# A change to a kernel

A Trainium2 kernel in Tile. Each change is traced through the code before it is run; then its result is given, and at the end why.

## The inputs

From the reference program:

~~~python
D_MODEL = 1024
BATCH = 1
SEQ = 1024
DEPTH = 1
DEC_BATCH = 1
DEC_SEQ = 32
PAST_LEN = 512
CHUNK = 64
D_MIX = D_MODEL
D_CONV = D_MIX // 2
D_RET = D_MIX - D_CONV
N_RET_HEADS = 4
HEAD_DIM = D_RET // N_RET_HEADS
CONV_WIDTH = 31
D_FF = 2816
ROPE_THETA = 10000.0
EPS = 1e-6
D_IN = 2 * D_CONV + 4 * D_RET
kernel_name = "hybrid_conformer_retention_stream_step"
_first_inputs = setup_inputs
_narrow_inputs = setup_inputs
~~~

The reference program's inputs, by name, type and shape:

~~~text
x_prompt: float32 [1, 1024, 1024]
x_sample: float32 [1, 32, 1024]
state_conv: float32 [1, 1, 30, 512]
state_ret: float32 [1, 1, 4, 128, 128]
ffn1_norm_pre: float32 [1, 1024]
ffn1_w_gate: float32 [1, 1024, 2816]
ffn1_w_up: float32 [1, 1024, 2816]
ffn1_w_down: float32 [1, 2816, 1024]
ffn1_norm_post: float32 [1, 1024]
mix_norm_pre: float32 [1, 1024]
w_in: float32 [1, 1024, 3072]
conv_w: float32 [1, 31, 512]
conv_b: float32 [1, 512]
conv_ln_g: float32 [1, 512]
conv_ln_b: float32 [1, 512]
ret_gn_g: float32 [1, 512]
w_out: float32 [1, 1024, 1024]
mix_norm_post: float32 [1, 1024]
ffn2_norm_pre: float32 [1, 1024]
ffn2_w_gate: float32 [1, 1024, 2816]
ffn2_w_up: float32 [1, 1024, 2816]
ffn2_w_down: float32 [1, 2816, 1024]
ffn2_norm_post: float32 [1, 1024]
~~~

## The kernel

This version passes the check below.

~~~python
import heapq
from contextlib import ExitStack
import numpy as np
import concourse.bass as bass
import concourse.tile as tile
from concourse import mybir
from concourse._compat import with_exitstack
F32 = mybir.dt.float32
F32R = mybir.dt.float32r
AF = mybir.ActivationFunctionType
ALU = mybir.AluOpType
P = 128
D = 1024
KD = D // P
FF = 2816
NF = FF // P
NP = NF // 2
TS = 32
TP = 1024
T = TS + TP
PAST = 512
Q = 264
HT = 2 * Q
GAP = 30
NCV = 4
CW = 31
H = 4
EPS = 1e-6
GAMMA = [1.0 - 2.0 ** (-5 - h) for h in range(H)]
NG, GW = 6, 88
RCH = [[(0, TS), (32, 124), (156, 124), (280, 124), (404, 124)],
       [(0, 106), (106, 106), (212, 106), (318, 105), (423, 105)]]
DBLK = [(0, 1), (1, 2), (3, 2), (5, 2), (7, 4)]
VEC = {}
_o = 0
for _n, _w in (("f1pre", 8), ("f1post", 8), ("mpre", 8), ("mpost", 8), ("f2pre", 8), ("f2post", 8),
               ("cw", NCV * CW), ("cb", NCV), ("lg", NCV), ("lb", NCV), ("gn", H), ("zc", H), ("ex", H)):
    VEC[_n] = _o
    _o += _w
NVEC = _o
WBUFS = 7
FBUFS = 4
TAP_STEP = 1.0
RET_DELAY = (6.0, 11.0, 4.0, 5.0)
SPREAD = 5.0
NORM_DELAY = (2.0, 3.0)
BEGIN_DELAY = 14.0
SPILL_STEP = (1.4, 2.8, 5.6, 9.0)
POST_STEP = 3.0
MAKE_STEP = (4.5, 9.0)
KEEP_DELAY = 5.0
NEXT_DELAY = (16.0, 3.0)
MM_US = 0.124
@with_exitstack
def layer_kernel(ctx: ExitStack, tc: tile.TileContext, a: dict, o: dict):
    nc = tc.nc
    PS = bass.MemoryType.PSUM
    cst = ctx.enter_context(tc.tile_pool(name="cst", bufs=1))
    tp = ctx.enter_context(tc.tile_pool(name="tp", bufs=8))
    wp = ctx.enter_context(tc.tile_pool(name="wp", bufs=WBUFS))
    fp = ctx.enter_context(tc.tile_pool(name="fp", bufs=FBUFS))
    sml = ctx.enter_context(tc.tile_pool(name="sml", bufs=2))
    psm = ctx.enter_context(tc.tile_pool(name="psm", bufs=1, space=PS))
    pss = ctx.enter_context(tc.tile_pool(name="pss", bufs=2, space=PS))
    drm = ctx.enter_context(tc.tile_pool(name="drm", bufs=1, space=bass.MemoryType.DRAM))
    vec = cst.tile([P, NVEC], F32, name="vec")
    idn = cst.tile([P, P], F32, name="idn")
    one = cst.tile([P, P], F32, name="one")
    msk = cst.tile([P, P], F32, name="msk")
    mhalf = cst.tile([P, 8], F32, name="mhalf")
    uid = [0]
    def nm(s):
        uid[0] += 1
        return f"{s}_{uid[0]}"
    now = [0.0]
    pend = []
    def at(t, fn):
        uid[0] += 1
        heapq.heappush(pend, (t, uid[0], fn))
    def later(dt, fn):
        at(now[0] + dt, fn)
    def advance(dt):
        now[0] += dt
        while pend and pend[0][0] <= now[0]:
            heapq.heappop(pend)[2]()
    def held(ins):
        if last_mm:
            tc.add_manual_dep(ins.ins, last_mm[0], mybir.DependencyInfo(
                mybir.DependencyClass.NoSync, mybir.DependencyReason.SCHED_ONLY), reason="load")
    def load(out, in_):
        held(nc.sync.dma_start(out=out, in_=in_))
    last_mm = []
    def step():
        t, _, fn = heapq.heappop(pend)
        now[0] = max(now[0], t)
        fn()
    def flush():
        while pend:
            step()
    def col(name, i):
        return vec[:, VEC[name] + i:VEC[name] + i + 1]
    def ftile(s):
        return fp.tile([P, 8, Q], F32, name=nm(s), tag="f")
    def gtile(s):
        return fp.tile([P, 8, Q], F32, name=nm(s), tag="g", bufs=2)
    def flat(x):
        return x.rearrange("p s c -> p (s c)")
    def stt(n, s, tag="st"):
        return pss.tile([P, 512], F32, name=nm(s), tag=tag)[:, :n]
    def split(x, n, dve):
        hi = wp.tile([P, 4 * P], F32R, name=nm("whi"), tag="wh")[:, :n]
        lo = wp.tile([P, 4 * P], F32R, name=nm("wlo"), tag="wl")[:, :n]
        nc.scalar.activation(hi, x[:, :n], AF.Copy)
        (nc.vector if dve else nc.gpsimd).tensor_tensor(lo, x[:, :n], hi, ALU.subtract)
        return hi, lo
    def raw():
        return wp.tile([P, 4 * P], F32, name=nm("raw"), tag="raw", bufs=5)
    def fetch(t, src, i, nk):
        nc.sync.dma_start(out=t.rearrange("p (k c) -> p k c", k=nk), in_=src[:, i])
    def prep(src, nk, kind, dve_lo, late):
        ws = []
        def seven():
            n = nk * P
            w, keep = src if isinstance(src, tuple) else (src, None)
            a11, a12, a21, a22, s2 = (raw()[:, :n] for _ in range(5))
            for t, i in ((a11, 0), (a21, 1), (a22, 2), (a12, 3)):
                fetch(t, w, i, nk)
            yield
            s1 = wp.tile([P, 4 * P], F32, name=nm("s1"), tag="s1", bufs=1)[:, :n]
            v = nc.vector
            v.tensor_tensor(s1, a21, a22, ALU.add)
            v.tensor_tensor(s2, s1, a11, ALU.subtract)
            v.tensor_tensor(a21, a11, a21, ALU.subtract)
            yield
            for p, x in enumerate((a11, s1, a12, s2, a12, a22, a21)):
                if p == 4:
                    v.tensor_tensor(a12, a12, s2, ALU.subtract)
                if keep and p in (0, 2, 5):
                    pair = []
                    for from_, t in zip(keep, ("wh", "wl")):
                        y = wp.tile([P, 4 * P], F32R, name=nm("w" + t), tag=t)
                        load(y.bitcast(F32), from_[:, (0, None, 1, None, None, 3)[p]])
                        pair.append(y)
                    ws.append(tuple(pair))
                else:
                    ws.append(split(x, n, p in dve_lo))
                yield
        def packed():
            n = nk * P
            per = 4 // nk
            r = [raw() for _ in range((6 + per) // per)]
            a11, s1, a12, s2, s4, a22, s3 = (r[p // per][:, p % per * n:p % per * n + n] for p in range(7))
            for t, i in ((a11, 0), (s3, 1), (a22, 2), (a12, 3)):
                fetch(t, src, i, nk)
            yield
            v = nc.vector
            v.tensor_tensor(s1, s3, a22, ALU.add)
            v.tensor_tensor(s2, s1, a11, ALU.subtract)
            v.tensor_tensor(s4, a12, s2, ALU.subtract)
            v.tensor_tensor(s3, a11, s3, ALU.subtract)
            yield
            for p, x in enumerate(r):
                m = min(per, 7 - p * per) * n
                hi, lo = split(x, m, p in dve_lo)
                ws.extend((hi[:, o:o + n], lo[:, o:o + n]) for o in range(0, m, n))
                yield
        def plain():
            n = nk * P
            w, kept = src if isinstance(src, tuple) else (src, ())
            t = []
            def get():
                t.append(raw()[:, :n])
                fetch(t[-1], w, (0, 3, 1, 2)[len(t) - 1], nk)
            for p in range(3 if late else 4):
                get()
            yield
            yield
            for p in range(4):
                if len(t) == p:
                    get()
                pair = split(t[p], n, p in dve_lo)
                ws.append(pair)
                for to, x in zip(kept, pair):
                    later(KEEP_DELAY, lambda to=to, x=x, p=p: nc.sync.dma_start(out=to[:, p], in_=x.bitcast(F32)))
                yield
        def ready_made():
            for p in range(4):
                tags = ("wh", "wl") if p < 3 else ("raw", "raw")
                pair = []
                for x, t in zip(src, tags):
                    w = wp.tile([P, 4 * P], F32R, name=nm("w" + t), tag=t, **({"bufs": 5} if t == "raw" else {}))
                    load(w.bitcast(F32), x[:, p])
                    pair.append(w)
                ws.append(tuple(pair))
            yield
        return ws, {"seven": seven, "packed": packed, "plain": plain, "made": ready_made}[kind]()
    made_w, to_make = {}, []
    def kept(name):
        made_w[name] = tuple(drm.tile([P, 4, 4 * P], F32, name=nm("wm")) for _ in range(2))
        return made_w[name]
    def make_later(name, src):
        hi, lo = kept(name)
        to_make.extend((src, hi, lo, q) for q in (0, 1))
    def unit_once(name, src, visit):
        if name in made_w:
            unit(made_w[name], 4, [visit], kind="made")
        else:
            unit((src, kept(name)), 4, [visit], kind="plain")
    def make_weights(dt):
        if to_make:
            later(dt, lambda x=to_make.pop(0): make_pair(*x))
    def make_pair(src, hi, lo, q):
        n = 4 * P
        g = flat(fp.tile([P, 8, Q], F32R, name=nm("mk"), tag="g", bufs=2))
        x, h = g[:, 0:2 * n], g[:, 2 * n:4 * n]
        for i, b in enumerate(((0, 3), (1, 2))[q]):
            load(x[:, i * n:(i + 1) * n].bitcast(F32).rearrange("p (k c) -> p k c", k=4), src[:, b])
        def split2():
            nc.scalar.activation(h, x.bitcast(F32), AF.Copy)
            nc.gpsimd.tensor_tensor(x, x.bitcast(F32), h, ALU.subtract)
        def store():
            for to, v in ((hi, h), (lo, x)):
                nc.sync.dma_start(out=to[:, 2 * q:2 * q + 2], in_=v.bitcast(F32).rearrange("p (a c) -> p a c", a=2))
        later(MAKE_STEP[0], split2)
        later(MAKE_STEP[1], store)
    PART = ((0, 0), (1, 0), (0, 1), (1, 1), (0, 2), (1, 3), (1, 2))
    def differences(b, d):
        v = nc.vector
        v.tensor_tensor(d[:, 0], b[:, 3], b[:, 0], ALU.subtract)
        v.tensor_tensor(d[:, 1], b[:, 2], d[:, 0], ALU.subtract)
        v.tensor_tensor(d[:, 2], b[:, 2], b[:, 3], ALU.subtract)
        v.tensor_tensor(d[:, 3], b[:, 1], d[:, 1], ALU.subtract)
    def ttiles():
        return [tp.tile([P, n, Q], F32R, name=nm(t), tag=t) for t, n in (("tah", 3), ("tal", 3), ("tbh", 4), ("tbl", 4))]
    def seven(t):
        return [(t[2 * a][:, i], t[2 * a + 1][:, i]) for a, i in PART]
    def tbuild(b, d, dst, j, kp):
        t = ttiles()
        nc.scalar.activation(t[0], b[:, 0:3], AF.Copy)
        nc.vector.tensor_tensor(t[1], b[:, 0:3], t[0], ALU.subtract)
        def rest():
            differences(b, d)
            nc.scalar.activation(t[2], d, AF.Copy)
            nc.vector.tensor_tensor(t[3], d, t[2], ALU.subtract)
            dst[j][kp] = seven(t)
        return t, rest
    def tplain(b, dst, j, kp):
        hi = tp.tile([P, 4, Q], F32R, name=nm("tbh"), tag="tbh")
        lo = tp.tile([P, 4, Q], F32R, name=nm("tbl"), tag="tbl")
        nc.scalar.activation(hi, b, AF.Copy)
        nc.vector.tensor_tensor(lo, b, hi, ALU.subtract)
        dst[j][kp] = four(hi, lo)
    def four(hi, lo):
        return [(hi[:, i], lo[:, i]) for i in (0, 3, 1, 2)]
    def pieces(f):
        return f[:, 0:4:3], f[:, 1:3]
    def bank(s, bufs):
        return psm.tile([P, 512], F32, name=nm(s), tag=s, bufs=bufs)[:, :Q]
    def ready(tj, nk):
        while len(tj) < nk or None in [tj.get(k) for k in range(nk)]:
            step()
    def visit_plain(ws, tj, nk, evict, after, between, early=False):
        blocks = [(m, s) for m in (0, 1) for s in (0, 1)]
        def part(m, s, k, ps):
            w = slice(k * P, (k + 1) * P)
            for i in (0, 1):
                (wh, wl), (xh, xl) = ws[2 * m + i], tj[k][2 * i + s]
                for n, (l, r) in enumerate(((wh, xh), (wh, xl), (wl, xh))):
                    mm = nc.tensor.matmul(ps, l[:, w], r, start=k == 0 and i == 0 and n == 0,
                                          stop=k == nk - 1 and i == 1 and n == 2)
            last_mm[:] = [mm.ins.name]
            advance(6 * MM_US)
        def out(m, s):
            return bank(*(("px", 2) if s == 0 else ("py", 1) if m else ("pz", 1)))
        if early:
            ps = {}
            for k in range(nk):
                while k not in tj:
                    step()
                for b in blocks:
                    if k == 0:
                        ps[b] = out(*b)
                    part(*b, k, ps[b])
                between()
            for b in blocks:
                evict(*b, ps[b])
        else:
            ready(tj, nk)
            for b in blocks:
                ps = out(*b)
                for k in range(nk):
                    part(*b, k, ps)
                between()
                evict(*b, ps)
        after()
    def visit(ws, tj, nk, dst, acc, after, between):
        ready(tj, nk)
        def first(to, ps):
            if acc:
                nc.vector.tensor_tensor(to, to, ps, ALU.add)
            else:
                nc.scalar.activation(to, ps, AF.Copy)
        def add(to, ps):
            nc.vector.tensor_tensor(to, to, ps, ALU.add)
        def product(p, ps, start):
            for k in range(nk):
                w = slice(k * P, (k + 1) * P)
                (wh, wl), (xh, xl) = ws[p], tj[k][p]
                for i, (l, r) in enumerate(((wh, xh), (wh, xl), (wl, xh))):
                    mm = nc.tensor.matmul(ps, l[:, w], r, start=start and k == 0 and i == 0,
                                          stop=k == nk - 1 and i == 2, skip_group_check=True)
                last_mm[:] = [mm.ins.name]
                advance(3 * MM_US)
            between()
        x = bank("px", 2)
        product(0, x, True)
        first(dst[0], x)
        z = bank("pz", 1)
        product(1, z, True)
        first(dst[3], z)
        y = bank("py", 1)
        product(2, y, True)
        add(dst[0], y)
        product(3, x, False)
        first(dst[1], x)
        product(4, z, False)
        add(dst[1], z)
        y = bank("py", 1)
        product(5, y, True)
        first(dst[2], y)
        product(6, x, False)
        add(dst[3], x)
        add(dst[2], x)
        after()
    program = []
    def unit(src, nk, visits, dve_lo=(), kind="seven"):
        program.append((src, nk, visits, dve_lo, kind))
    trickle = []
    def run(opening):
        made = [prep(s, nk, kind, dl, n > 0 and program[n - 1][4] == "made") for n, (s, nk, _, dl, kind) in enumerate(program)]
        made.append(([], iter(())))
        next(made[0][1])
        opening()
        for _ in made[0][1]:
            pass
        next(made[1][1])
        for n, (src, nk, visits, _, kind) in enumerate(program):
            ws = made[n][0]
            nxt = made[n + 1][1]
            each = 4 if kind in ("plain", "made") else 7
            total = each * len(visits)
            if n + 1 < len(program):
                nkind = program[n + 1][4]
                pieces_ = {"seven": 7, "packed": (7 * program[n + 1][1] + 3) // 4, "plain": 4, "made": 1}[nkind]
                if nkind == kind == "seven":
                    plan = [max(0, total - 8 - (total > 7) * 3)] + [total - 7 + i for i in range(7)]
                else:
                    plan = [0] + [total - 1 - (pieces_ - 1 - i) * max(1, min(2, (total - 1) // pieces_)) for i in range(pieces_)]
            else:
                plan = []
            count = [0]
            def between():
                i = count[0]
                count[0] += 1
                for _ in range(plan.count(i)):
                    next(nxt, None)
                while trickle and trickle[0][0] <= now[0]:
                    trickle.pop(0)[1]()
            for before, tj, dst, acc, after in visits:
                if before:
                    before()
                if kind in ("plain", "made"):
                    visit_plain(ws, tj, nk, dst, after, between, acc)
                else:
                    visit(ws, tj, nk, dst(), acc, after, between)
            for _ in nxt:
                pass
            if n + 2 < len(program):
                next(made[n + 2][1])
            made[n] = None
    class Norm:
        def __init__(self, n, hold=False):
            self.n, self.got, self.hold = n, 0, hold
        def add(self, x, dt=0.0, sq=None):
            def first(sq=sq):
                if sq is None:
                    sq = fp.tile([P, 4, Q], F32, name=nm("sq"), tag="sq", bufs=1)
                nc.scalar.activation(sq, x, AF.Square)
                a, b = sq[:, 0:4:2], sq[:, 1:4:2]
                if self.got:
                    nc.vector.tensor_tensor(self.ss, self.ss, a, ALU.add)
                    nc.vector.tensor_tensor(self.ss, self.ss, b, ALU.add)
                else:
                    self.ss = fp.tile([P, 2, Q], F32, name=nm("ss"), tag="ss", bufs=2)
                    nc.vector.tensor_tensor(self.ss, a, b, ALU.add)
                self.got += 1
            if dt:
                later(dt, first)
            else:
                first()
        def finish(self, inv, mul, done, dt=NORM_DELAY):
            def first():
                assert self.got == self.n
                sp = stt(8, "sp")
                for g in range(NG):
                    s, c = divmod(g * GW, Q)
                    mm = nc.tensor.matmul(sp[:GW, g:g + 1], self.ss[:, s, c:c + GW], one[:, 0:1], start=True, stop=True)
                    if self.hold:
                        held(mm)
                v = sml.tile([P, 8], F32, name=nm("v"), tag="v")[:GW, :NG]
                r = sml.tile([P, 8], F32, name=nm("r"), tag="r")
                nc.vector.tensor_scalar(v, sp[:GW, :NG], inv / mul ** 2, EPS / mul ** 2, ALU.mult, ALU.add)
                nc.gpsimd.tensor_tensor(r[:GW, :NG], v, mhalf[:GW, :NG], ALU.pow)
                def second():
                    rb = self.ss
                    for s in range(2):
                        bc = stt(Q, "bc", "op")
                        for c in range(Q // GW):
                            g = s * (Q // GW) + c
                            nc.tensor.matmul(bc[:, c * GW:(c + 1) * GW], r[:GW, g:g + 1].to_broadcast([GW, P]), idn[:GW, :GW],
                                             start=True, stop=True)
                        nc.scalar.activation(rb[:, s], bc, AF.Copy)
                    done(rb)
                later(dt[1], second)
            later(dt[0], first)
    def half(j):
        return slice(j * HT, (j + 1) * HT)
    def two(x):
        return x.rearrange("p (s c) -> p s c", s=2)
    def groups(fs):
        return [f[:, 4 * i:4 * i + 4] for f in fs for i in (0, 1)]
    def pre_norm(j, bs, nrm, g, dst, also=None, plain=False, dt=NORM_DELAY, then=lambda: None, slow=False, keep=None):
        def done(rb):
            if keep is not None:
                keep["rb"] = rb
                later(0.1, lambda: go(rb))
            else:
                go(rb)
        def go(rb):
            if also is not None:
                ex = [tp.tile([P, 4, Q], F32R, name=nm("ex"), tag=t) for t in ("tbh", "tbl")]
            rest = []
            def scaled(kp, b):
                for i, x in enumerate(pieces(b)):
                    nc.vector.scalar_tensor_tensor(x, x, col(g, 2 * kp + i), rb, ALU.mult, ALU.mult)
                if plain:
                    tplain(b, dst, j, kp)
            for kp, b in enumerate(bs):
                if slow:
                    later(SPREAD * kp, lambda kp=kp, b=b: scaled(kp, b))
                    continue
                scaled(kp, b)
                if plain:
                    continue
                if kp % 2 == 0:
                    d = gtile("df")
                t, r = tbuild(b, d[:, 4 * (kp % 2):4 * (kp % 2) + 4], dst, j, kp)
                if also is not None:
                    hi, lo = (x[:, kp] for x in ex)
                    nc.scalar.activation(hi, b[:, 3], AF.Copy)
                    nc.vector.tensor_tensor(lo, b[:, 3], hi, ALU.subtract)
                    r11, r21, r22 = ((t[0][:, i], t[1][:, i]) for i in range(3))
                    also[j][kp] = [r11, (hi, lo), r21, r22]
                    rest.append(r)
                else:
                    r()
            for i, r in enumerate(rest):
                if keep is not None:
                    later(11.0 + 3.0 * i, r)
                else:
                    r()
            then()
        nrm.finish(1.0 / D, 1.0, done, dt)
    def residual(j, res):
        xs = []
        for k in range(KD):
            t = "tah" if k % 2 else "tal"
            xs.append(tp.tile([P, 3, Q], F32, name=nm("xs"), tag=t)[:, 0:2])
            load(flat(xs[k]), res[k, :, half(j)])
        return xs
    def post_norm(j, fs, nrm, xs, g, mul, out, gpre, dst, also=None, plain=False, slow=False):
        def done(rb):
            n2 = Norm(4)
            def pair(kp, b):
                for k, y in zip((2 * kp, 2 * kp + 1), pieces(b)):
                    nc.vector.scalar_tensor_tensor(y, y, col(g, k), rb, ALU.mult, ALU.mult)
                    nc.vector.tensor_tensor(y, y, xs[k], ALU.add)
                    nc.sync.dma_start(out=two(out[k, :, half(j)]), in_=y)
                if gpre is not None:
                    n2.add(b, 1.5 if slow else 2.5)
            for kp, b in enumerate(groups(fs)):
                if slow or gpre is not None:
                    later((SPREAD if slow else 2.5) * kp, lambda kp=kp, b=b: pair(kp, b))
                else:
                    pair(kp, b)
            if gpre is not None:
                pre_norm(j, groups(fs), n2, gpre, dst, also if j == 0 else None, plain,
                         (4 * SPREAD, 4.0) if slow else NEXT_DELAY, slow=slow)
        nrm.finish(1.0 / D, mul, done, (4.0, 4.0) if slow else NORM_DELAY)
    def ffn(xt, wgu, wdn, res, gpost, out, gpre, nxt, lead, first, key):
        hth = drm.tile([NP, 2, P, 7, Q], F32, name=nm("hth"))
        htl = drm.tile([NP, 2, P, 7, Q], F32, name=nm("htl"))
        hb = {}
        def up_unit(fp_, j):
            def gate_dst():
                f = hb[fp_, j] = ftile("h")
                return [f[:, i] for i in (0, 3, 1, 2)]
            def gate_after():
                f = hb[fp_, j]
                nc.scalar.activation(f[:, 0:4], f[:, 0:4], AF.Silu)
            def up_dst():
                f = hb[fp_, j]
                return [f[:, i] for i in (4, 7, 5, 6)]
            def up_after():
                f = hb[fp_, j]
                nc.vector.tensor_tensor(f[:, 0:4], f[:, 0:4], f[:, 4:8], ALU.mult)
                spill()
            def spill():
                f = hb.pop((fp_, j))
                raw4 = fp_ >= DBLK[-1][0]
                hi = fp.tile([P, 8, Q], F32R, name=nm("hh"), tag="g", bufs=2)
                lo = fp.tile([P, 8, Q], F32R, name=nm("hl"), tag="g", bufs=2)
                def part(a, b, o):
                    nc.scalar.activation(hi[:, a:b], f[:, a + o:b + o], AF.Copy)
                    nc.vector.tensor_tensor(lo[:, a:b], f[:, a + o:b + o], hi[:, a:b], ALU.subtract)
                def store():
                    n = 4 if raw4 else 7
                    nc.sync.dma_start(out=hth[fp_, j, :, :n], in_=hi[:, :n].bitcast(F32))
                    nc.sync.dma_start(out=htl[fp_, j, :, :n], in_=lo[:, :n].bitcast(F32))
                if raw4:
                    later(SPILL_STEP[0], lambda: part(0, 4, 0))
                    later(SPILL_STEP[2], store)
                    return
                later(SPILL_STEP[0], lambda: part(0, 3, 0))
                later(SPILL_STEP[1], lambda: differences(f[:, 0:4], f[:, 4:8]))
                later(SPILL_STEP[2], lambda: part(3, 7, 1))
                later(SPILL_STEP[3], store)
            def place(m, s):
                return hb[fp_, j][:, ((0, 3), (1, 2))[m][s]]
            def gate_before():
                hb[fp_, j] = ftile("h")
            raw_x = key == 1 and fp_ == 0
            def gate_evict(m, s, ps):
                if raw_x:
                    while "rb" not in un:
                        step()
                    nc.vector.tensor_tensor(place(m, s), ps, un["rb"][:, s], ALU.mult)
                    ps = place(m, s)
                nc.scalar.activation(place(m, s), ps, AF.Silu)
            def up_evict(m, s, ps):
                if raw_x:
                    nc.vector.tensor_tensor(place(m, s), place(m, s), un["rb"][:, s], ALU.mult)
                nc.vector.tensor_tensor(place(m, s), place(m, s), ps, ALU.mult)
            if j == 0 and fp_ < lead:
                x = un if raw_x else first[j]
                return (gate_before, x, gate_evict, fp_ == 0, lambda: None), (None, x, up_evict, False, spill)
            return (None, xt[j], gate_dst, False, gate_after), (None, xt[j], up_dst, False, up_after)
        for j in (0, 1):
            for f in range(lead):
                for i in (0, 1):
                    if j == 0:
                        unit_once((key, f, i), wgu[f, i], up_unit(f, j)[i])
                    else:
                        unit((wgu[f, i], made_w[key, f, i]), 4, [up_unit(f, j)[i]], (4,))
        for f in range(lead, NP):
            vs = [up_unit(f, j) for j in (0, 1)]
            for i in (0, 1):
                v0, v1 = vs[0][i], vs[1][i]
                if f == NP - 1 and i == 1:
                    v1 = (lambda: build(0, 2, 8.0, 0.0), *v1[1:])
                unit(wgu[f, i], 4, [v0, v1])
        ys = [[], []]
        sums = [None, None]
        xs = [None, None]
        def alloc():
            for j in (0, 1):
                ys[j] += [ftile("ys"), ftile("ys")]
        hts = [[{}, {}] for _ in DBLK]
        def load_t(b, j, k):
            kp = DBLK[b][0] + k
            if b == len(DBLK) - 1:
                t = [tp.tile([P, 4, Q], F32R, name=nm(x), tag=x) for x in ("tbh", "tbl")]
                hts[b][j][k] = four(*t)
                parts = [(t[0], hth, slice(0, 4)), (t[1], htl, slice(0, 4))]
            else:
                t = ttiles()
                hts[b][j][k] = seven(t)
                parts = list(zip(t, (hth, htl, hth, htl), (slice(0, 3), slice(0, 3), slice(3, 7), slice(3, 7))))
            return [lambda x=x, n=n, src=src: load(x.bitcast(F32), src[kp, j, :, n]) for x, src, n in parts]
        def build(b, free, us, wait):
            nk = DBLK[b][1]
            todo = [(j, k) for j in (0, 1) for k in range(nk)]
            n = min(free, len(todo))
            for i, (j, k) in enumerate(todo):
                t = now[0] + (us / n * i if i < n else wait)
                parts = 2 if b == len(DBLK) - 1 else 4
                for q in range(parts):
                    def one(q=q, j=j, k=k):
                        if q == 0:
                            got[b, j, k] = load_t(b, j, k)
                        got[b, j, k][q]()
                    trickle.append((t + (us / n / parts * q if i < n else 0.0), one))
        got = {}
        for b, (k0, nk) in enumerate(DBLK):
            last = b == len(DBLK) - 1
            def dn_visit(m, j, before, b=b, last=last):
                def block(i, s):
                    return ys[j][m // 2][:, 4 * (m % 2) + ((0, 3), (1, 2))[i][s]]
                def dst():
                    return [block(i, s) for i in (0, 1) for s in (0, 1)]
                def evict(i, s, ps):
                    nc.vector.tensor_tensor(block(i, s), block(i, s), ps, ALU.add)
                def after():
                    if last:
                        if m == 0:
                            sums[j] = Norm(4)
                            xs[j] = residual(j, res)
                        sums[j].add(ys[j][m // 2][:, 4 * (m % 2):4 * (m % 2) + 4])
                        if m == 3:
                            post_norm(j, ys[j], sums[j], xs[j], gpost, 0.5, out, gpre, nxt, None, True, j == 1 and gpre is not None)
                return (before, hts[b][j], evict if last else dst, not last and b > 0, after)
            def start(b=b, nk=nk):
                if b == 0:
                    alloc()
                if b + 1 < len(DBLK):
                    us = 21 * nk * MM_US
                    build(b + 1, 8 - 2 * nk, max(5 * us, 16.0), 7 * us)
            def make_first():
                for i in range(len(to_make) if key == 1 else 0):
                    make_weights(1.0 + 7.5 * i)
            src = [wdn[m, :, :, k0:k0 + nk] for m in range(4)]
            if last:
                for j in (0, 1):
                    for m in range(4):
                        unit(src[m], nk, [dn_visit(m, j, make_first if m == j == 0 else None)], (), "plain")
            else:
                for m in range(4):
                    unit(src[m], nk, [dn_visit(m, j, start if m == j == 0 else None) for j in (0, 1)], (), "packed")
    def mixer(xt, wt):
        cd = drm.tile([NCV, P, T], F32, name="cd")
        rd = drm.tile([H, P, T], F32, name="rd")
        sd = drm.tile([H, P, P], F32, name="sd")
        cf = {}
        hf = {}
        U0 = 4 * Q
        S = {}
        turn = {}
        def conv_unit(i, j):
            nu = HT + (CW - 1) * (2 - j)
            def before():
                f = cf[i, j] = ftile("cu")
                u = flat(f)[:, U0:U0 + nu]
                if j == 0:
                    load(u[:, 0:CW - 1], a["sconv"][:, i, :])
                    held(nc.gpsimd.memset(u[:, CW - 1 + TS:2 * (CW - 1) + TS], 0.0))
                else:
                    nc.gpsimd.tensor_copy(u[:, 0:CW - 1], cf[i])
            def evict(m, s, ps):
                f = cf[i, j]
                u = flat(f)[:, U0:U0 + nu]
                if m == 0:
                    nc.scalar.activation(f[:, s], ps, AF.Sigmoid)
                else:
                    o0 = (CW - 1) * (2 - j) + s * Q
                    c0 = TS if j == s == 0 else 0
                    nc.vector.tensor_tensor(u[:, o0 + c0:o0 + Q], f[:, s, c0:], ps[:, c0:], ALU.mult)
                    if c0:
                        nc.vector.tensor_tensor(u[:, CW - 1:CW - 1 + TS], f[:, s, :TS], ps[:, :TS], ALU.mult)
            def after():
                f = cf[i, j]
                x = flat(f)
                u = x[:, U0:U0 + nu]
                if j == 0:
                    nc.sync.dma_start(out=o["convs"][:, i, :], in_=u[:, TS:TS + CW - 1])
                    tl = sml.tile([P, CW - 1], F32, name=nm("tl"), tag=f"tl{i}", bufs=1)
                    nc.gpsimd.tensor_copy(tl, u[:, nu - (CW - 1):])
                    cf[i] = tl
                else:
                    nc.sync.dma_start(out=o["convp"][:, i, :], in_=u[:, nu - (CW - 1):])
                m = nu - (CW - 1)
                cc = x[:, 0:m]
                w = VEC["cw"] + i * CW
                taps.append((i, j, u, cc, m, w, 0))
                if len(taps) == 1:
                    at(now[0], lambda: tap(now[0]))
            return (before, xt[j], evict, False, after)
        taps = []
        def tap(t0):
            i, j, u, cc, m, w, t = taps[0]
            if t == 0:
                nc.vector.tensor_scalar(cc, u[:, 0:m], vec[:, w:w + 1], col("cb", i), ALU.mult, ALU.add)
            else:
                nc.vector.scalar_tensor_tensor(cc, u[:, t:t + m], vec[:, w + t:w + t + 1], cc, ALU.mult, ALU.add)
            if t + 1 < CW:
                taps[0] = (i, j, u, cc, m, w, t + 1)
            else:
                taps.pop(0)
                cf.pop((i, j))
                if j == 0:
                    nc.sync.dma_start(out=cd[i, :, 0:TS], in_=cc[:, 0:TS])
                    nc.sync.dma_start(out=cd[i, :, TS:HT], in_=cc[:, TS + GAP:])
                else:
                    nc.sync.dma_start(out=cd[i, :, half(1)], in_=cc)
                done.add(("c", i, j))
                go_on(j)
            if taps:
                at(t0 + TAP_STEP, lambda: tap(t0 + TAP_STEP))
        done = set()
        def go_on(j):
            if ("x", j) not in done:
                return
            if all(("c", i, j) in done for i in range(NCV)) and ("cn", j) not in done:
                done.add(("cn", j))
                jobs.append(lambda: conv_norm(j))
            if all(("r", h, j) in done for h in range(H)) and ("rb", j) not in done:
                done.add(("rb", j))
                jobs.append(lambda: ret_build(j))
            next_job()
        jobs, busy = [], []
        def next_job():
            if jobs and not busy:
                busy.append(1)
                later(0.5, jobs.pop(0))
        def job_done():
            busy.clear()
            next_job()
        def conv_norm(j):
            f = gtile("cn")
            bs = groups([f])
            cs = [x for b in bs for x in pieces(b)]
            for i in range(NCV):
                load(cs[i], two(cd[i, :, half(j)]))
            s = fp.tile([P, 2, Q], F32, name=nm("cs"), tag="ss", bufs=2)
            for i in range(1, NCV):
                nc.vector.tensor_tensor(s, s if i > 1 else cs[0], cs[i], ALU.add)
            def mean():
                for b in range(2):
                    mb = stt(Q, "mb", "op")
                    nc.tensor.matmul(mb, one, s[:, b], start=True, stop=True)
                    for i in range(NCV):
                        nc.vector.scalar_tensor_tensor(cs[i][:, b], mb, -1.0 / (NCV * P), cs[i][:, b], ALU.mult, ALU.add)
                n2 = Norm(2)
                n2.add(bs[0], 3.0)
                n2.add(bs[1], 4.5)
                n2.finish(1.0 / (NCV * P), 1.0, scale, (7.0, 3.0))
            def scale(rb):
                for i in range(NCV):
                    nc.vector.tensor_tensor(cs[i], cs[i], rb, ALU.mult)
                    nc.scalar.activation(cs[i], cs[i], AF.Silu, scale=col("lg", i), bias=col("lb", i))
                    if i % 2:
                        tplain(bs[i // 2], wt, j, i // 2)
                job_done()
            later(5.0, mean)
        def ret_build(j):
            f = gtile("rf")
            for h in range(H):
                load(pieces(f[:, 4 * (h // 2):4 * (h // 2) + 4])[h % 2], two(rd[h, :, half(j)]))
            for i in (0, 1):
                tplain(f[:, 4 * i:4 * i + 4], wt, j, 2 + i)
            job_done()
        def head_unit(h, j):
            def qk_before():
                hf[h, j] = ftile("hd")
                if h == 0:
                    for x, t in (("cos", "tah"), ("sin", "tal")):
                        hf[x] = tp.tile([P, 3, Q], F32, name=nm(x), tag=t)[:, 0:2]
                        load(hf[x], two(a[x][:, half(j)]))
                hf["sw"] = [tp.tile([P, 3, Q], F32, name=nm("sw"), tag=t)[:, 0:2] for t in ("tah", "tal")]
            def qk_evict(m, s, ps):
                sw = hf["sw"][m][:, s]
                nc.scalar.activation(sw[0:64], ps[64:128], AF.Copy)
                nc.scalar.activation(sw[64:128], ps[0:64], AF.Copy)
                nc.vector.tensor_tensor(hf[h, j][:, 2 * m + s], ps, hf["cos"][:, s], ALU.mult)
            def qk_after():
                f = hf[h, j]
                for m, sw in enumerate(hf["sw"]):
                    t = f[:, 2 * m:2 * m + 2]
                    nc.vector.tensor_tensor(sw, sw, hf["sin"], ALU.mult)
                    nc.vector.tensor_tensor(t, t, sw, ALU.add)
            def vg_evict(m, s, ps):
                nc.scalar.activation(hf[h, j][:, 4 + 2 * m + s], ps, AF.Silu if m else AF.Copy)
            def vg_after():
                f = hf[h, j]
                t = {x: flat(f[:, 2 * i:2 * i + 2]) for i, x in enumerate("qkvg")}
                for c, (r0, L) in enumerate(RCH[j]):
                    retain(h, j, c, r0, L, t)
            return (qk_before, xt[j], qk_evict, False, qk_after), (None, xt[j], vg_evict, False, vg_after)
        def retain(h, j, c, r0, L, t):
            smp = j == 0 and c == 0
            rt = RET_DELAY
            q, k, v = (t[x][:, r0:r0 + L] for x in "qkv")
            def first():
                kvs = stt(3 * P, "kvs")
                kp, vp, sp = kvs[:, 0:P], kvs[:, P:2 * P], kvs[:, 2 * P:2 * P + L]
                nc.tensor.transpose(kp[:L], k, idn)
                nc.tensor.transpose(vp[:L], v, idn)
                nc.tensor.matmul(sp[:L], k, q, start=True, stop=True)
                kt = sml.tile([P, P], F32, name=nm("kt"), tag="kt")
                nc.scalar.activation(kt[:L], kp[:L], AF.Copy, scale=float(GAMMA[h] ** L))
                vt = sml.tile([P, P], F32, name=nm("vt"), tag="vt")
                nc.scalar.activation(vt[:L], vp[:L], AF.Copy, scale=vec[:L, VEC["zc"] + h:VEC["zc"] + h + 1])
                sm = sml.tile([P, P], F32, name=nm("sm"), tag="sm")
                nc.vector.tensor_tensor(sm[:L, :L], sp[:L], msk[:L, :L], ALU.mult)
                later(rt[0], lambda: second(kt, vt, sm))
            def second(kt, vt, sm):
                if smp:
                    R = sml.tile([P, P], F32, name=nm("st0"), tag="S", bufs=3)
                    load(R, a["sret"][:, h, :])
                elif j == 1 and c == 0:
                    R = sml.tile([P, P], F32, name=nm("st1"), tag="S", bufs=3)
                    load(R, sd[h])
                else:
                    R = S.get(h)
                uo = stt(2 * P, "uo", "op")
                up, op = uo[:, 0:P], uo[:, P:2 * P]
                nc.tensor.matmul(up, kt[:L], vt[:L], start=True, stop=True)
                nc.tensor.matmul(op[:L], sm[:L, :L], vt[:L], start=True, stop=R is None)
                if R is not None:
                    nc.tensor.matmul(op[:L], q, R, start=False, stop=True)
                Sn = sml.tile([P, P], F32, name=nm("S"), tag="S", bufs=3)
                if R is None:
                    nc.scalar.activation(Sn, up, AF.Copy)
                else:
                    nc.vector.scalar_tensor_tensor(Sn, R, float(GAMMA[h] ** L), up, ALU.mult, ALU.add)
                if smp:
                    nc.sync.dma_start(out=o["rets"][:, h, :], in_=Sn)
                else:
                    S[h] = Sn
                    if r0 + L == HT:
                        nc.sync.dma_start(out=o["retp"][:, h, :] if j else sd[h], in_=Sn)
                bs = sml.tile([P, 6], F32, name=nm("bs"), tag="bs")
                mv = sml.tile([P, 2], F32, name=nm("mv"), tag="mv")
                nc.vector.bn_stats(bs[:L], op[:L])
                nc.vector.bn_aggr(mv[:L], bs[:L])
                rs = sml.tile([P, 2], F32, name=nm("rs"), tag="rs")
                nc.vector.tensor_scalar(rs[:L, 0:1], mv[:L, 1:2], vec[:L, VEC["ex"] + h:VEC["ex"] + h + 1], None, ALU.add)
                nc.gpsimd.tensor_tensor(rs[:L, 1:2], rs[:L, 0:1], mhalf[:L, 0:1], ALU.pow)
                on = sml.tile([P, P], F32, name=nm("on"), tag="on")
                nc.vector.tensor_scalar(on[:L], op[:L], mv[:L, 0:1], rs[:L, 1:2], ALU.subtract, ALU.mult)
                later(rt[1], lambda: third(on))
            def third(on):
                rp = stt(L, "rp")
                nc.tensor.transpose(rp, on[:L], idn[:L, :L])
                r = t["g"][:, r0:r0 + L]
                nc.vector.scalar_tensor_tensor(r, rp, col("gn", h), r, ALU.mult, ALU.mult)
                if c == len(RCH[j]) - 1:
                    nc.sync.dma_start(out=rd[h, :, half(j)], in_=t["g"])
                    hf.pop((h, j))
                    done.add(("r", h, j))
                    go_on(j)
            at = max(now[0] + rt[2], turn.get(h, 0.0))
            turn[h] = at + rt[3]
            later(at - now[0], first)
        def free(j):
            done.add(("x", j))
            go_on(j)
        return conv_unit, head_unit, free
    def out_proj(wt, res, gpost, out, gpre, nxt, also):
        ys = [[], []]
        sums = [None, None]
        xs = []
        def o_visit(m, j):
            def before():
                if m % 2 == 0:
                    ys[j].append(ftile("ys"))
                if m == j == 0:
                    to_make.extend(to_make2)
                    for i in range(len(to_make)):
                        make_weights(20.0 + 7.0 * i)
            def evict(i, s, ps):
                nc.scalar.activation(ys[j][m // 2][:, 4 * (m % 2) + ((0, 3), (1, 2))[i][s]], ps, AF.Copy)
            def after():
                if m == 0:
                    sums[j] = Norm(4)
                    if j == 0:
                        xs[:] = [residual(0, res), residual(1, res)]
                sums[j].add(ys[j][m // 2][:, 4 * (m % 2):4 * (m % 2) + 4])
                if m == 3:
                    post_norm(j, ys[j], sums[j], xs[j], gpost, 1.0, out, gpre, nxt, also)
            return (before, wt[j], evict, False, after)
        for j in (0, 1):
            for m in range(4):
                unit_once(("wo", m), a["wo"][m], o_visit(m, j))
    x1 = drm.tile([KD, P, T], F32, name="x1")
    x2 = drm.tile([KD, P, T], F32, name="x2")
    xt = [[{}, {}] for _ in range(4)]
    nc.sync.dma_start(out=vec, in_=a["vec"])
    nc.vector.memset(one, 1.0)
    nc.vector.memset(mhalf, -0.5)
    first = [[{}, {}], [{}, {}]]
    un = {}
    def fetch_x(j, q):
        f = ftile("x")
        for k in range(4):
            to = pieces(f[:, 4 * (k // 2):4 * (k // 2) + 4])[k % 2]
            nc.sync.dma_start(out=to, in_=two(a["x"][4 * q + k, :, half(j)]))
        return f
    inp = [None, None]
    def opening():
        inp[0] = [fetch_x(0, q) for q in (0, 1)]
        nc.sync.dma_start(out=idn, in_=a["idn"])
        at(0.0, lambda: begin(0))
        at(0.0, others)
    def others():
        inp[1] = [fetch_x(1, q) for q in (0, 1)]
        nc.sync.dma_start(out=msk, in_=a["msk"])
    def begin(j):
        bs = groups(inp[j])
        nrm = Norm(4, j == 1)
        if j == 0:
            sq = [gtile("sq"), gtile("sq")]
        for i, b in enumerate(bs):
            if j == 0:
                hi = tp.tile([P, 4, Q], F32R, name=nm("uh"), tag="tbh")
                lo = tp.tile([P, 4, Q], F32R, name=nm("ul"), tag="tbl")
                for n, (x, h, l) in enumerate(zip(pieces(b), pieces(hi), pieces(lo))):
                    g = col("f1pre", 2 * i + n)
                    nc.scalar.activation(h, x, AF.Copy, scale=g)
                    nc.vector.scalar_tensor_tensor(l, x, g, h, ALU.mult, ALU.subtract)
                un[i] = four(hi, lo)
            nrm.add(b, 0.0 if j == 0 else 2.0 * i, sq[i // 2][:, 4 * (i % 2):4 * (i % 2) + 4] if j == 0 else None)
        pre_norm(j, bs, nrm, "f1pre", xt[0], first[0] if j == 0 else None, False, (9.5, 2.0) if j == 0 else (12.0, 4.0),
                 (lambda: later(BEGIN_DELAY, lambda: begin(1))) if j == 0 else lambda: None, keep=un if j == 0 else None)
    win = a["win"]
    for x in "h0 c0 c1 h1".split():
        i = int(x[1])
        for u in (i,) if x[0] == "c" else (4 + 2 * i, 5 + 2 * i):
            make_later(("win", u), win[u])
    ffn(xt[0], a["wgu1"], a["wd1"], a["x"], "f1post", x1, "mpre", xt[1], 3, first[0], 1)
    to_make2 = []
    for f in (0, 1):
        for i in (0, 1):
            x = kept((2, f, i))
            to_make2.extend((a["wgu2"][f, i], *x, q) for q in (0, 1))
    conv, head, free = mixer(xt[1], xt[2])
    def cu(i, j):
        unit_once(("win", i), win[i], conv(i, j))
    def hu(h, j):
        for i, v in enumerate(head(h, j)):
            unit_once(("win", 4 + 2 * h + i), win[4 + 2 * h + i], v)
    for j in (0, 1):
        for x in ("h0", "c0", "c1", "h1", "c2", "h2", "c3", "h3") if j == 0 else ("c0", "c1", "h0", "c2", "h1", "c3", "h2", "h3"):
            (cu if x[0] == "c" else hu)(int(x[1]), j)
        src, nk, ((b, tj, dst, acc, after),), dl, pl = program[-1]
        def then(after=after, j=j):
            after()
            free(j)
        program[-1] = (src, nk, [(b, tj, dst, acc, then)], dl, pl)
    out_proj(xt[2], x1, "mpost", x2, "f2pre", xt[3], first[1])
    ffn(xt[3], a["wgu2"], a["wd2"], x2, "f2post", o["y"], None, None, 3, first[1], 2)
    run(opening)
    flush()
def constants():
    half = P // 2
    pos = np.concatenate([np.arange(PAST, PAST + TS), np.arange(TP)]).astype(np.float32)
    inv = (np.float64(10000.0) ** (-np.arange(half) / half)).astype(np.float32)
    ang = (pos[None, :] * inv[:, None]).astype(np.float32).astype(np.float64)
    cos, sin = np.cos(ang), np.sin(ang)
    s = P ** -0.5
    g = np.array(GAMMA)
    i = np.arange(P)
    msk = i[None, :] >= i[:, None]
    zc = s * g[None, :] ** (-(i[:, None] + 1.0))
    ex = EPS * g[None, :] ** (-2.0 * (i[:, None] + 1.0))
    f = lambda v: np.ascontiguousarray(v, dtype=np.float32)
    return dict(
        cos=f(np.concatenate([cos, cos])), sin=f(np.concatenate([-sin, sin])),
        msk=f(msk), idn=f(np.eye(P)),
    ), f(np.concatenate([zc, ex], axis=1))
def kernel(**inputs):
    import concourse.bacc as bacc
    from concourse.bass_utils import run_bass_kernel_spmd
    w = {k: np.asarray(v) for k, v in inputs.items()}
    def blocks(m, pairs):
        t = m.reshape(m.shape[0] // P, P, m.shape[1] // P, P)
        return np.ascontiguousarray(np.stack([
            np.stack([t[0::2, :, c1], t[0::2, :, c2], t[1::2, :, c2], t[1::2, :, c1]], axis=0).transpose(2, 0, 1, 3)
            for c1, c2 in pairs]))
    def cols(v):
        return v.reshape(-1, P).T
    arrays, tails = constants()
    x = np.concatenate([w["x_sample"][0], w["x_prompt"][0]], axis=0)
    arrays["x"] = np.ascontiguousarray(x.T).reshape(KD, P, T)
    even = lambda n: [(2 * i, 2 * i + 1) for i in range(n // 2)]
    for i in ("1", "2"):
        arrays["wgu" + i] = np.stack([blocks(w[f"ffn{i}_w_gate"][0], even(NF)), blocks(w[f"ffn{i}_w_up"][0], even(NF))], axis=1)
        arrays["wd" + i] = blocks(w[f"ffn{i}_w_down"][0], even(KD))
    arrays["win"] = blocks(w["w_in"][0], [(4 + i, i) for i in range(NCV)] + [p for h in range(H) for p in ((8 + h, 12 + h), (16 + h, 20 + h))])
    arrays["wo"] = blocks(w["w_out"][0], even(KD))
    arrays["sconv"] = np.ascontiguousarray(w["state_conv"][0, 0].T.reshape(NCV, P, CW - 1).transpose(1, 0, 2))
    arrays["sret"] = np.ascontiguousarray(w["state_ret"][0, 0].transpose(1, 0, 2))
    arrays["vec"] = np.ascontiguousarray(np.concatenate(
        [cols(w[n][0]) for n in ("ffn1_norm_pre", "ffn1_norm_post", "mix_norm_pre", "mix_norm_post", "ffn2_norm_pre", "ffn2_norm_post")]
        + [w["conv_w"][0].T.reshape(NCV, P, CW).transpose(1, 0, 2).reshape(P, NCV * CW)]
        + [cols(w[n][0]) for n in ("conv_b", "conv_ln_g", "conv_ln_b", "ret_gn_g")] + [tails], axis=1))
    nc = bacc.Bacc("TRN2", target_bir_lowering=False, num_devices=1, dynamic_dma_scratch_size=1024)
    ins = {k: nc.dram_tensor("in_" + k, v.shape, mybir.dt.from_np(v.dtype), kind="ExternalInput").ap() for k, v in arrays.items()}
    shapes = {"y": (KD, P, T), "convp": (P, NCV, CW - 1), "convs": (P, NCV, CW - 1), "retp": (P, H, P), "rets": (P, H, P)}
    outs = {k: nc.dram_tensor("out_" + k, s, F32, kind="ExternalOutput").ap() for k, s in shapes.items()}
    with tile.TileContext(nc, schedule_with_timeline_sim=True) as tc:
        layer_kernel(tc, ins, outs)
    r = run_bass_kernel_spmd(nc, [{"in_" + k: v for k, v in arrays.items()}], core_ids=[0]).results[0]
    y = r["out_y"].reshape(D, T).T
    conv = lambda v: v.transpose(2, 1, 0).reshape(1, 1, CW - 1, NCV * P)
    ret = lambda v: v.transpose(1, 0, 2)[None, None]
    return (np.ascontiguousarray(y[None, TS:]), np.ascontiguousarray(y[None, :TS]), conv(r["out_convp"]), ret(r["out_retp"]),
            conv(r["out_convs"]), ret(r["out_rets"]))
~~~

## The check

Each version is built for the chip and then run in the instruction-level simulator with its race detector on. The run must end, and the outputs must be finite and agree with the reference within bounds. A version can fail by a data race, a semaphore race, a deadlock, NaN or inf, wrong values, a read of memory that it has not written, or a refusal by the build. The simulator fills memory that was never written with NaN and refuses most reads of bytes that still belong to an earlier tile. Tile gives a tile its slot at its first write; tiles of one tag take their slots in the order in which the code first writes them, while other ready work may be reordered; a deadlock over slots is found when the kernel is built. The race detector takes semaphore waits and drains, with what follows from them, as order. Queue order serves between TensorE's matmuls and transposes, except in the row-tile case below; on another engine it does not order a compute instruction's write after an earlier compute instruction's read, whatever the distance. It also counts as data races, when nothing orders them, two engines on one PSUM bank and 32-partition quadrant, reads included; two matmuls from different row tiles of one tiling mode into one bank and quadrant; and two Pool instructions in which different Q7 cores both read or both write the same 16 partitions, the cores being counted from each operand's start partition. A wait on an engine's compute instruction covers its earlier compute instructions. Most reads of SBUF or PSUM bytes last written under another tensor's name are refused, padding included.

## Change 1, to the kernel above

~~~diff
--- before.py
+++ after.py
@@ -83,9 +83,9 @@
         now[0] += dt
         while pend and pend[0][0] <= now[0]:
             heapq.heappop(pend)[2]()
-    def held(ins):
-        if last_mm:
-            tc.add_manual_dep(ins.ins, last_mm[0], mybir.DependencyInfo(
+    def held(ins, after=None):
+        if after or last_mm:
+            tc.add_manual_dep(ins.ins, after or last_mm[0], mybir.DependencyInfo(
                 mybir.DependencyClass.NoSync, mybir.DependencyReason.SCHED_ONLY), reason="load")
     def load(out, in_):
         held(nc.sync.dma_start(out=out, in_=in_))
@@ -442,7 +442,9 @@
             rest = []
             def scaled(kp, b):
                 for i, x in enumerate(pieces(b)):
-                    nc.vector.scalar_tensor_tensor(x, x, col(g, 2 * kp + i), rb, ALU.mult, ALU.mult)
+                    ins = nc.vector.scalar_tensor_tensor(x, x, col(g, 2 * kp + i), rb, ALU.mult, ALU.mult)
+                    if keep is not None:
+                        held(ins)
                 if plain:
                     tplain(b, dst, j, kp)
             for kp, b in enumerate(bs):
@@ -517,34 +519,40 @@
                 spill()
             def spill():
                 f = hb.pop((fp_, j))
+                d = f[1] if isinstance(f, list) else f[:, 4:8]
+                f = f[0] if isinstance(f, list) else f
                 raw4 = fp_ >= DBLK[-1][0]
                 hi = fp.tile([P, 8, Q], F32R, name=nm("hh"), tag="g", bufs=2)
                 lo = fp.tile([P, 8, Q], F32R, name=nm("hl"), tag="g", bufs=2)
-                def part(a, b, o):
-                    nc.scalar.activation(hi[:, a:b], f[:, a + o:b + o], AF.Copy)
-                    nc.vector.tensor_tensor(lo[:, a:b], f[:, a + o:b + o], hi[:, a:b], ALU.subtract)
+                def part(a, b, x):
+                    nc.scalar.activation(hi[:, a:b], x, AF.Copy)
+                    nc.vector.tensor_tensor(lo[:, a:b], x, hi[:, a:b], ALU.subtract)
                 def store():
                     n = 4 if raw4 else 7
                     nc.sync.dma_start(out=hth[fp_, j, :, :n], in_=hi[:, :n].bitcast(F32))
                     nc.sync.dma_start(out=htl[fp_, j, :, :n], in_=lo[:, :n].bitcast(F32))
                 if raw4:
-                    later(SPILL_STEP[0], lambda: part(0, 4, 0))
+                    later(SPILL_STEP[0], lambda: part(0, 4, f[:, 0:4]))
                     later(SPILL_STEP[2], store)
                     return
-                later(SPILL_STEP[0], lambda: part(0, 3, 0))
-                later(SPILL_STEP[1], lambda: differences(f[:, 0:4], f[:, 4:8]))
-                later(SPILL_STEP[2], lambda: part(3, 7, 1))
+                later(SPILL_STEP[0], lambda: part(0, 3, f[:, 0:3]))
+                later(SPILL_STEP[1], lambda: differences(f[:, 0:4], d))
+                later(SPILL_STEP[2], lambda: part(3, 7, d))
                 later(SPILL_STEP[3], store)
             def place(m, s):
-                return hb[fp_, j][:, ((0, 3), (1, 2))[m][s]]
+                f = hb[fp_, j]
+                return (f[0] if isinstance(f, list) else f)[:, ((0, 3), (1, 2))[m][s]]
             def gate_before():
-                hb[fp_, j] = ftile("h")
+                if raw_x:
+                    hb[fp_, j] = [tp.tile([P, 4, Q], F32, name=nm("h"), tag=t) for t in ("tbh", "tbl")]
+                else:
+                    hb[fp_, j] = ftile("h")
             raw_x = key == 1 and fp_ == 0
             def gate_evict(m, s, ps):
                 if raw_x:
                     while "rb" not in un:
                         step()
-                    nc.vector.tensor_tensor(place(m, s), ps, un["rb"][:, s], ALU.mult)
+                    un["evicted"] = nc.vector.tensor_tensor(place(m, s), ps, un["rb"][:, s], ALU.mult).ins.name
                     ps = place(m, s)
                 nc.scalar.activation(place(m, s), ps, AF.Silu)
             def up_evict(m, s, ps):
~~~

### Trace

1. The diff, hunk by hunk.
- `held` gains `after=None`; no caller passes it.
- `scaled` in `pre_norm`: with `keep` set, each VectorE `scalar_tensor_tensor` gets a NoSync edge to `last_mm[0]`. Only `begin(0)` passes `keep`.
- `spill`: `d` and `f` are unpacked from a list or sliced from the ftile; `part` takes its source as an argument.
- `place` unpacks the list.
- `gate_before`: for `raw_x`, two `[P, 4, Q]` F32 tiles of tags "tbh" and "tbl" in pool `tp` (bufs=8) replace one tile of tag "f".
- `gate_evict` stores an instruction name in `un["evicted"]`.

2. Slices in `spill`. The old `part(0, 3, 0)` read `f[:, 0:3]`, `part(0, 4, 0)` read `f[:, 0:4]`, and `part(3, 7, 1)` read `f[:, 4:8]`, which is the new `d`. For an ftile nothing moves. For the list, `f[0]` rows 0, 3, 1, 2 are written by `gate_evict` through `place`, and all four rows of `d` by `differences(f[:, 0:4], d)` at delay 2.8, before `part(3, 7, d)` at 5.6. Every read has its writer under the same name. All operands are fp32 SBUF on VectorE or ScalarE, which is legal.

3. Which visits make the list? `raw_x = key == 1 and fp_ == 0` also holds for j = 1, but `gate_before` is returned only under `if j == 0 and fp_ < lead`. For j = 1 `gate_dst` makes an ftile. The list exists for (0, 0) of the first FFN alone.

4. Does the key "evicted" upset `ready(un, 4)`? It tests `len(tj) < nk` and `tj.get(k)` for k in 0..3; `un` holds 0..3 after `begin(0)`, so an extra string key is harmless.

5. Space: the new tiles have the size of the other "tbh" and "tbl" tiles, 4·264·4 = 4224 bytes, so the pool does not grow. What changes is the count of live tiles per tag.

6. Code order at the start. `run` calls `opening`, which queues `begin(0)` and `others` at time 0. Unit 0 (gate, f = 0, `early` true) calls `gate_before`, which only names the tiles. `while k not in tj: step()` runs `begin(0)`: `uh` and `ul` for i = 0..3 are written, tiles 1 to 4 of "tbh" and "tbl". The norm's `first` is queued at 9.5. Each `part` advances 0.744; sixteen give 11.904. `first` fires at the 13th part (9.672) and queues `second` at 11.672, which fires at the 16th part (11.904). `done` sets `un["rb"]` and queues `go` at 12.004. The four `gate_evict` calls follow with no `advance`, so `h` ("tbh") is first written as tile 5.

7. Unit 1 (up, f = 0) runs its first `part`, to 12.648, and `go` fires. Per kp, `tbuild` writes tah and tal; `ex` ("tbh", "tbl") is first written at kp = 0: "tbh" tile 6, "tbl" tile 5. The `rest` closures, which write `t[2]` ("tbh") and `t[3]` ("tbl"), go to 12.648 + 11 + 3i = 23.648, 26.648, 29.648, 32.648. `begin(1)` goes to 26.648.

8. Can the new `held` edge close a cycle? `last_mm` then names the last matmul of unit 1's first part. That matmul needs `un` tiles, the up weights and a "px" slot freed by `gate_evict(0, 0)`. None of these depends on `scaled`. The edge points back in code order and only delays `scaled`.

9. Unit 1 ends at 11.904 + 11.904 = 23.808; `rest` 0 fires in its last part: "tbh" tile 7, "tbl" tile 6. All readers of the `un` tiles are now traced, so tiles 1 to 4 are released once those matmuls end. `spill` queues `part(0, 3)` at 25.208, `differences` at 26.608 (`d`, "tbl" tile 7), `part(3, 7, d)` at 29.408, the store at 32.808. `rest` 1..3 give "tbh" tiles 8, 9, 10 and "tbl" tiles 8, 9, 10. Tiles 9 and 10 take slots of `un`, whose last readers are unit 1's matmuls, and those need nothing written later. After 29.408 `h` and `d` have no reader. The peak fits eight slots.

10. Later pressure on these tags: `begin(1)` leads to `go` for j = 1 near 43 to 44, adding four tiles per tag. Live then: `ex`, four from `rest`, four new, nine in all, until `ex` is released after unit 5. `h` and `d` are done by then. The "f" tag gates that stage, so it is counted next.

11. Tag "f", four slots. Before: x(0,0), x(0,1), x(1,0), x(1,1), with h(0,0) as a fifth that waited for x(0,0), whose last readers are the `rest` closures. Does that order match the passing code? `others` runs at the first `advance`, so four x tiles are written before h(0,0), and h(0,0) had to wait until `rest` 1 ended; `rest` 0 and 1 need "tbh" tiles 6 and 7 only in the old count and no eviction, so it resolved. Now h(0,0) leaves "f". The next "f" tile is h(1,0), first written in unit 2 near 26.8. It needs x(0,0) released, so `rest` 0 and 1.

12. Can `rest` 0 and 1 finish without h(1,0)? They use `d = gtile("df")`, tag "g", two slots. Order of first writes on "g": sq, sq, df0 (23.648), hh (25.208, `hi`), hl (25.208, `lo`), df1 (29.648, first written by `rest` 2). `hl` is a third live tile beside df0 and hh. It waits for df0's release, after `rest` 1, traced at 26.648. `rest` 1 needs df0, x(0,0), and "tbh" tile 8 and "tbl" tile 8 in write order. In "tbl", tile 7 is `d`, first written by `differences`, which reads `h` after the four `up_evict` calls and after nothing from `hl`: `part(0, 3)` and `differences` both only read `h`. So `d` is written, then `rest` 1's `t[3]`, df0 is released, and `hl` gets its slot. The chain has no loop.

13. df1 waits for hh, released by the store after `part(3, 7, d)`, which needs `d`, hh and hl; step 12 provides them. Unit 2's matmuls read `first[0]` (tah, tal, `ex`), all written in `go`. Its evictions need h(1,0), available after `rest` 1. With one fewer "f" tile, h(1,0) takes x(0,0)'s slot, h(2,0) the slot of x(0,1), earlier than before.

14. Races: the new tiles are pool tiles with Tile's dependencies. The PSUM reads in `gate_evict` are unchanged: VectorE reads `ps`, ScalarE then works on SBUF. `.ins.name` is used the same way on `mm` and is a plain lookup.

15. Weighing. No slice, operand or space fault was found. The riskiest new access is the first write of `d` as "tbl" tile 7, ahead of `rest` 1's `t[3]`, while `hl` waits for df0; it closes because `differences(f[:, 0:4], d)` depends on `h`, on the first write of "tbl" tile 6 in `rest` 0 and on a free slot among eight, and none of these needs `hl`. A slot deadlock under another schedule is the remaining risk. The forecast is a pass.

Verdict before the run: it passes the check (chance of passing: 77 in 100).

### Result

The version passed the check.

## Why change 1 passed

A near version deadlocked:

~~~text
DeadlockException: Deadlock detected!
Tile px_135_409 (needed by I-410, InstMatmult from kernel.py::269) is waiting for a slot of tag 'px' of pool 'psm' (bufs=2); all of that tag's slots are held by px_102_233, px_106_258.
Tile pz_165_486 (needed by I-487, InstMatmult from kernel.py::269) is waiting for a slot of tag 'pz' of pool 'psm' (bufs=1); all of that tag's slots are held by pz_105_251.
Tile py_175_552 (needed by I-553, InstMatmult from kernel.py::269) is waiting for a slot of tag 'py' of pool 'psm' (bufs=1); all of that tag's slots are held by py_107_265.
[cut]
~~~

From that version to this one (the hunks that bear on the fault; one other is left out):

~~~diff
--- before.py
+++ after.py
@@ -445,5 +445,5 @@
                     ins = nc.vector.scalar_tensor_tensor(x, x, col(g, 2 * kp + i), rb, ALU.mult, ALU.mult)
                     if keep is not None:
-                        held(ins, keep["evicted"])
+                        held(ins)
                 if plain:
                     tplain(b, dst, j, kp)
@@ -531,15 +533,19 @@
                     nc.sync.dma_start(out=htl[fp_, j, :, :n], in_=lo[:, :n].bitcast(F32))
                 if raw4:
-                    later(SPILL_STEP[0], lambda: part(0, 4, 0))
+                    later(SPILL_STEP[0], lambda: part(0, 4, f[:, 0:4]))
                     later(SPILL_STEP[2], store)
                     return
-                later(SPILL_STEP[0], lambda: part(0, 3, 0))
-                later(SPILL_STEP[1], lambda: differences(f[:, 0:4], f[:, 4:8]))
-                later(SPILL_STEP[2], lambda: part(3, 7, 1))
+                later(SPILL_STEP[0], lambda: part(0, 3, f[:, 0:3]))
+                later(SPILL_STEP[1], lambda: differences(f[:, 0:4], d))
+                later(SPILL_STEP[2], lambda: part(3, 7, d))
                 later(SPILL_STEP[3], store)
             def place(m, s):
-                return hb[fp_, j][:, ((0, 3), (1, 2))[m][s]]
+                f = hb[fp_, j]
+                return (f[0] if isinstance(f, list) else f)[:, ((0, 3), (1, 2))[m][s]]
             def gate_before():
-                hb[fp_, j] = ftile("h")
+                if raw_x:
+                    hb[fp_, j] = [tp.tile([P, 4, Q], F32, name=nm("h"), tag=t) for t in ("tbh", "tbl")]
+                else:
+                    hb[fp_, j] = ftile("h")
             raw_x = key == 1 and fp_ == 0
             def gate_evict(m, s, ps):
~~~

Tag "f" has four slots (`FBUFS = 4`), and the four `fetch_x` tiles fill them before the first eviction. In the near version `gate_before` made `ftile("h")`, a fifth tile, whose first write needs an x tile released. The two tiles of `inp[0]` are released only after `scaled` and the delayed `rest` closures. `held(ins, keep["evicted"])` put `scaled` behind the last eviction, which closes a cycle. The evictions never run, so px_102_233, px_106_258, pz_105_251 and py_107_265, likely the first gate unit's four banks, stay held, and I-410, likely the up unit's first matmul, waits for 'px'. The message is cut and shows no wait on "f"; that link comes from the code. The kernel before the change also had `ftile("h")`, but `scaled` had no edge there.

Here `held(ins)` points at a matmul of the up unit's first part, which still needs a 'px' slot freed by a gate eviction. The protecting line is therefore the `tp.tile(...)` list in `gate_before`: `h` is the fifth "tbh" tile of eight slots and waits for no x tile. `held(ins)` with `ftile("h")` would likely close the same cycle (not run).

The rule comes from the check's statement and the code: a tile gets its slot at its first write, so a scheduling edge must not depend on a slot that the held instruction frees.

On a chip. No chip run of this version is shown, and a pass in the simulator leaves that open.

The trace in hindsight. No step that bears on the result is false. Two are loose: in step 2 the `hi` and `lo` tiles are F32R, not F32, and step 14's order of VectorE on `ps`, then ScalarE on SBUF, holds for the `raw_x` unit only. Step 8 decided it, with steps 6 and 11. Its claim "None of these depends on `scaled`" is true only because `h` left tag "f"; step 8 did not name that line, and step 11 noted the move without linking it to the new edge. Step 15 therefore ranked `d` as the riskiest access, while the near run points at the edge and the slot of `h`. Step 14 rested on unseen builder behaviour for `.ins.name` on a VectorE instruction; the pass settles that, and settles the slot deadlock doubt for this build.

To carry over. When a manual scheduling edge is added in a Tile kernel, follow its target back through slot waits (PSUM bank, its eviction, the slot of the eviction's output tile) and check that none of those slots is freed only by the held instruction.
